# A change to a kernel

A Trainium2 kernel in Tile. Each change is traced through the code before it is run; then its result is given, and at the end why.

## The inputs

From the reference program:

~~~python
D_MODEL = 1024
BATCH = 1
SEQ = 256
DEPTH = 1
N_MIXERS = 3
N_LAYERS_A = len(range(0, DEPTH, N_MIXERS))
N_LAYERS_B = len(range(1, DEPTH, N_MIXERS))
N_LAYERS_C = len(range(2, DEPTH, N_MIXERS))
DEEPNORM_ALPHA = (2.0 * DEPTH) ** 0.25
DEEPNORM_BETA = (8.0 * DEPTH) ** -0.25
LN_EPS = 1e-5
A_HEADS = 8
A_HEAD_DIM = D_MODEL // A_HEADS
MOBA_BLOCK = 256
MOBA_TOPK = 3
MOBA_Q_CHUNK = 16
REL_BUCKETS = 32
REL_MAX_DIST = 128
B_GROUPS = 8
B_WIDTH = 2 * D_MODEL
B_CHUNK = 128
C_HEADS = 4
C_KEY_DIM = D_MODEL // 2
C_VAL_DIM = D_MODEL
C_DK = C_KEY_DIM // C_HEADS
C_DV = C_VAL_DIM // C_HEADS
C_GATE_RANK = 16
C_GATE_NORMALIZER = 16.0
C_CHUNK = 64
C_IN_WIDTH = 2 * C_KEY_DIM + 2 * C_VAL_DIM + C_GATE_RANK
N_EXPERTS = 32
TOP_K = 4
D_EXPERT = D_MODEL
SWIGLU_LIMIT = 7.0
SWIGLU_ALPHA = 1.702
MOE_ROW_BLOCK = 128
kernel_name = "hybrid_moba_gmlp_gla_moe_deepnorm"
_drawn_inputs = setup_inputs
def setup_inputs(seed: int = 0) -> dict:
    key = jax.random.key(seed)
    ks = jax.random.split(key, 23)
    f32 = jnp.float32
    D = D_MODEL
    def nrm(k, shape, scale):
        return jax.random.normal(k, shape, f32) * scale
    return {
        "x": nrm(ks[0], (BATCH, SEQ, D), 1.0),
        "rel_bias": nrm(ks[1], (REL_BUCKETS, A_HEADS), 0.5),
        "a_w_in": nrm(ks[2], (N_LAYERS_A, D, 3 * D), D ** -0.5),
        "a_w_out": nrm(ks[3], (N_LAYERS_A, D, D), D ** -0.5 * DEEPNORM_BETA),
        "b_w_in": nrm(ks[4], (N_LAYERS_B, D, 2 * B_WIDTH), D ** -0.5),
        "b_ln_g": 1.0 + nrm(ks[5], (N_LAYERS_B, B_WIDTH), 0.02),
        "b_ln_b": nrm(ks[6], (N_LAYERS_B, B_WIDTH), 0.02),
        "b_w_s": nrm(ks[7], (N_LAYERS_B, B_GROUPS, B_CHUNK, B_CHUNK), B_CHUNK ** -0.5),
        "b_b_s": 1.0 + nrm(ks[8], (N_LAYERS_B, B_GROUPS, B_CHUNK), 0.02),
        "b_w_out": nrm(ks[9], (N_LAYERS_B, B_WIDTH, D), B_WIDTH ** -0.5 * DEEPNORM_BETA),
        "c_w_in": nrm(ks[10], (N_LAYERS_C, D, C_IN_WIDTH), D ** -0.5),
        "c_w_gk_up": nrm(ks[11], (N_LAYERS_C, C_GATE_RANK, C_KEY_DIM), C_GATE_RANK ** -0.5),
        "c_b_gk": nrm(ks[12], (N_LAYERS_C, C_KEY_DIM), 0.1),
        "c_norm_g": 1.0 + nrm(ks[13], (N_LAYERS_C, C_DV), 0.02),
        "c_w_out": nrm(ks[14], (N_LAYERS_C, C_VAL_DIM, D), C_VAL_DIM ** -0.5 * DEEPNORM_BETA),
        "ln_g": 1.0 + nrm(ks[15], (DEPTH, 2, D), 0.02),
        "ln_b": nrm(ks[16], (DEPTH, 2, D), 0.02),
        "moe_w_router": nrm(ks[17], (DEPTH, D, N_EXPERTS), D ** -0.5),
        "moe_b_router": nrm(ks[18], (DEPTH, N_EXPERTS), 0.01),
        "moe_w_gate_up": nrm(ks[19], (DEPTH, N_EXPERTS, D, 2 * D_EXPERT), D ** -0.5),
        "moe_b_gate_up": nrm(ks[20], (DEPTH, N_EXPERTS, 2 * D_EXPERT), 0.01),
        "moe_w_down": nrm(ks[21], (DEPTH, N_EXPERTS, D_EXPERT, D), D_EXPERT ** -0.5 * DEEPNORM_BETA),
        "moe_b_down": nrm(ks[22], (DEPTH, N_EXPERTS, D), 0.01),
    }
def setup_inputs(seed=0):
    import zlib
    import numpy as np
    out = dict(_drawn_inputs(seed))
    spreads = {}
    factors = {'moe_b_router': 3.173, 'moe_b_gate_up': 8.0, 'moe_b_down': 8.0}
    for name, (base, spread) in spreads.items():
        noise = np.random.default_rng([zlib.crc32(name.encode()), seed]).standard_normal(out[name].shape)
        drawn = base * np.exp(spread * noise) if base else spread * noise
        out[name] = __import__('jax').numpy.asarray(drawn.astype(out[name].dtype))
    for name, factor in factors.items():
        out[name] = (out[name] * factor).astype(out[name].dtype)
    return out
~~~

## The kernel

This version passes the check below.

~~~python
import itertools
import math
from contextlib import ExitStack
import numpy as np
import concourse.bass as bass
import concourse.tile as tile
from concourse import mybir
from concourse._compat import with_exitstack
F32 = mybir.dt.float32
FR = mybir.dt.float32r
BF = mybir.dt.bfloat16
I32 = mybir.dt.int32
U32 = mybir.dt.uint32
AF = mybir.ActivationFunctionType
OP = mybir.AluOpType
AX = mybir.AxisListType
PSUM = bass.MemoryType.PSUM
DRAM = bass.MemoryType.DRAM
S, D, H, DH = 256, 1024, 8, 128
NE, TOPK = 32, 4
KT = D // 128
CAP = 64
OFF = 1000.0
ALPHA = 2.0 ** 0.25
EPS = 1e-5
LIMIT = 7.0
SW_ALPHA = 1.702
NEG = -1.0e30
BIG = 3.0e38
BUCKETS, MAX_DIST = 32, 128
W_SLOTS = 24
CONV = 3
C_ID, C_IOTA, C_E32, C_TRI, C_EV, C_CV, C_PM, C_LN = 0, 128, 256, 288, 416, 512, 608, 609
C_W = C_LN + 4 * KT
def shape_consts():
    c = np.zeros((128, C_LN), np.float32)
    c[:, C_ID:C_ID + 128] = np.eye(128)
    c[:, C_IOTA:C_IOTA + 128] = np.arange(128) % CAP - OFF
    c[:, C_E32:C_E32 + 32] = np.arange(32)
    c[:, C_TRI:C_TRI + 128] = np.triu(np.ones((128, 128)), 1)
    c[:, C_EV:C_EV + 96] = np.tile(np.arange(32), 3)
    c[:, C_CV:C_CV + 96] = np.repeat(CAP * np.arange(1, 4), 32)
    c[:, C_PM] = np.arange(128) % 32
    rel = np.arange(256)
    half = BUCKETS // 2
    nf = np.maximum(rel, 1).astype(np.float32)
    large = half + (np.log(nf / np.float32(half)) / np.float32(math.log(MAX_DIST / half))
                    * np.float32(BUCKETS - half)).astype(np.int32)
    bucket = np.where(rel < half, rel, np.minimum(large, BUCKETS - 1))
    onehot = (np.arange(BUCKETS)[:, None] == bucket[None, :]).astype(np.float32)
    return c, onehot
@with_exitstack
def tile_decoder_layer(ctx: ExitStack, tc, a, out):
    nc = tc.nc
    ctx.enter_context(tc.manual_schedule())
    cst = ctx.enter_context(tc.tile_pool(name="cst", bufs=1))
    wp = ctx.enter_context(tc.tile_pool(name="wp", bufs=W_SLOTS))
    dr = ctx.enter_context(tc.tile_pool(name="dr", bufs=1, space=DRAM))
    def small(name, w, p=128, dt=F32):
        return cst.tile([p, w], dt, name=name)
    c = small("c", C_W)
    posm = cst.tile([128, 2, NE], F32, name="posm")
    gates = cst.tile([128, 2, NE], F32, name="gates")
    om = small("om", 96)
    n_i = small("n_i", 1, dt=I32)
    ones = small("ones", 128)
    eps = small("eps", 1)
    ident = c[:, C_ID:C_ID + 128]
    iotam = c[:, C_IOTA:C_IOTA + 128]
    e32 = c[:, C_E32:C_E32 + 32]
    tri = c[:, C_TRI:C_TRI + 128]
    gbT = c[:, C_LN:C_LN + 4 * KT]
    used = [0]
    w_tiles = {}
    def slot(name, dt=F32):
        used[0] += 1
        assert used[0] <= W_SLOTS
        return wp.tile([128, 2048], dt, name=name, tag="w")
    def free_slots():
        return W_SLOTS - used[0]
    def drop(n=1):
        used[0] -= n
        prefetch()
    def source(key):
        kind, e, k = key
        if kind == "in":
            return a["w_in"][e, :, k * 4:(k + 1) * 4, :]
        if kind == "out":
            return a["w_out"][k * 256:(k + 1) * 256, :].rearrange("(k p) c -> p k c", k=2)
        if kind == "gu":
            return a["w_gu"][e, k * 128:(k + 1) * 128, :].rearrange("(o p) c -> p o c", o=1)
        return a["w_dn"][e, k * 256:(k + 1) * 256, :].rearrange("(k p) c -> p k c", k=2)
    ORDER = [0, 2, 1, 3, 4, 5]
    todo = [("in", b, i) for b in ORDER for i in range(2)] + [("out", 0, j) for j in range(4)]
    for e in range(NE):
        todo += [("gu", e, k) for k in range(KT)] + [("dn", e, j) for j in range(4)]
    todo.reverse()
    reserve = [W_SLOTS]
    def fetch(pieces=1):
        key = todo.pop()
        src = source(key)
        t = slot("w")
        k = src.shape[1]
        for i in range(pieces):
            ks = slice(i * k // pieces, (i + 1) * k // pieces)
            nc.sync.dma_start(t.rearrange("p (k c) -> p k c", k=k)[:, ks], src[:, ks])
        w_tiles[key] = t
    def prefetch():
        while todo and free_slots() > reserve[0]:
            fetch(1 if len(todo) > 1 else 2)
    def take(key):
        return w_tiles[key]
    def done(key):
        w_tiles.pop(key)
        drop()
    def split(key, hi_engine, pieces=2, between=None):
        w = take(key)
        hi, lo = slot("whi", FR), slot("wlo", FR)
        n = 2048 // pieces
        for i in range(pieces):
            s = slice(i * n, (i + 1) * n)
            hi_engine(hi[:, s], w[:, s])
            nc.vector.tensor_tensor(lo[:, s], w[:, s], hi[:, s].bitcast(F32), op=OP.subtract)
            if between:
                between(i)
        w_tiles["hi", key], w_tiles["lo", key] = hi, lo
        done(key)
    def done_split(key):
        done(("hi", key))
        done(("lo", key))
    def act_copy(o, i):
        nc.scalar.copy(o, i)
    HALVES = (slice(0, 512), slice(512, 1024))
    LAST = (slice(512, 768), slice(768, 1024))
    class Stats:
        def __init__(self, pool, tag, parts=2):
            self.st = pool.tile([128, parts, 6], F32, name=f"st_{tag}")
            self.t = pool.tile([128, 8], F32, name=f"rs_{tag}")
            self.mean, self.var, self.sd, self.v, self.u, self.rstd = (self.t[:, i:i + 1] for i in range(6))
        def add(self, i, r):
            nc.vector.bn_stats(self.st[:, i], r)
        def root(self):
            nc.vector.bn_aggr(self.t[:, 0:2], self.st.rearrange("p a b -> p (a b)"))
            nc.scalar.activation(self.sd, self.var, AF.Sqrt, bias=eps)
            nc.vector.tensor_scalar(self.v, self.var, EPS, None, op0=OP.add)
        def finish(self):
            y, u = self.rstd, self.u
            nc.vector.reciprocal(y, self.sd)
            nc.vector.scalar_tensor_tensor(u, y, y, self.v, op0=OP.mult, op1=OP.mult)
            nc.vector.tensor_scalar(u, u, -0.5, 1.5, op0=OP.mult, op1=OP.add)
            nc.vector.tensor_scalar(y, y, u, None, op0=OP.mult)
        def normal(self, r):
            for s in HALVES:
                nc.vector.tensor_scalar(r[:, s], r[:, s], self.mean, self.rstd, op0=OP.subtract, op1=OP.mult)
    hctx = ExitStack()
    hp = hctx.enter_context(tc.tile_pool(name="hp", bufs=1))
    pacc = hctx.enter_context(tc.tile_pool(name="pacc", bufs=4, space=PSUM))
    psc = hctx.enter_context(tc.tile_pool(name="psc", bufs=2, space=PSUM))
    p1 = hctx.enter_context(tc.tile_pool(name="p1", bufs=1, space=PSUM))
    xh, xl = (slot(n, FR).rearrange("p (k s) -> p k s", k=KT) for n in ("xh", "xl"))
    BT, QT, V = (slot(n) for n in ("BT", "QT", "V"))
    x, gb1, V = (t.rearrange("p (t d) -> p t d", t=2) for t in (BT, QT, V))
    BT, QT, KTt = (t.rearrange("p (h s) -> p h s", h=H) for t in (BT, QT, slot("KTt")))
    rb = hp.tile([32, H], F32, name="rb")
    oh = hp.tile([32, 256], F32, name="oh")
    rrow = hp.tile([H, 383], F32, name="rrow")
    router = hp.tile([128, KT + 1, NE], F32, name="router")
    wr, br = router[:, :KT], router[:, KT]
    oh_, ol_ = xh, xl
    xT = slot("xT")
    xT3 = xT.rearrange("p (k s) -> p k s", k=KT)
    key0 = todo.pop()
    w0 = slot("w")
    w_tiles[key0] = w0
    w03 = w0.rearrange("p (k c) -> p k c", k=4)
    X_PARTS = (slice(0, 1), slice(1, 4), slice(4, 8))
    for i in range(4):
        if i < 2:
            nc.sync.dma_start(xT3[:, X_PARTS[i]], a["xT"][:, X_PARTS[i]])
        nc.sync.dma_start(w03[:, i:i + 1], source(key0)[:, i:i + 1])
    nc.sync.dma_start(xT3[:, X_PARTS[2]], a["xT"][:, X_PARTS[2]])
    fetch(2)
    nc.sync.dma_start(rb, a["rel_bias"])
    nc.sync.dma_start(oh, a["onehot"])
    for _ in range(4):
        fetch()
    nc.vector.memset(ones, 1.0)
    nc.vector.memset(eps, EPS)
    warm = p1.tile([128, 512], F32, name="p_tp")
    for i in range(9):
        nc.tensor.matmul(warm[:, :128], ones, ones, start=i == 0, stop=i == 8)
    nc.vector.memset(rrow[:, 0:127], NEG)
    rd = dr.tile([H, 383], F32, name="rd")
    def rel_bias():
        pr = p1.tile([128, 512], F32, name="p_tp")
        nc.tensor.matmul(pr[:H, :256], rb, oh, start=True, stop=True)
        nc.vector.tensor_copy(rrow[:, 127:383], pr[:H, :256])
        nc.sync.dma_start(rd, rrow)
        fetch()
        nc.sync.dma_start(BT, bass.AP(tensor=rd.tensor, offset=rd.offset,
                                      ap=[[1, 128], [383, H], [1, S]]))
        nc.sync.dma_start(c, a["consts"])
        nc.sync.dma_start(router.rearrange("p k e -> p (k e)"), a["router"])
    def split_x(s):
        xhf, xlf = (t.rearrange("p k s -> p (k s)") for t in (xh, xl))
        act_copy(xhf[:, s], xT[:, s])
        nc.vector.tensor_tensor(xlf[:, s], xT[:, s], xhf[:, s].bitcast(F32), op=OP.subtract)
    split_x(slice(0, 256))
    split(key0, act_copy, 4, lambda i: split_x(slice(256 << i, 512 << i)) if i < 2 else None)
    split_x(slice(1024, 2048))
    drop()
    split(("in", ORDER[0], 1), act_copy, 4)
    chunks = [("in", b, i) for b in ORDER for i in range(2)] + [("out", 0, j) for j in range(4)]
    ahead = {k: n for k, n in zip(chunks, chunks[1:])}
    split_done = set(chunks[:2])
    def split_next(key):
        n = ahead.get(key)
        if n and n not in split_done:
            split_done.add(n)
            split(n, act_copy)
    def parts(key, k):
        return tuple(take((p, key)).rearrange("p (k c) -> p k c", k=k) for p in ("hi", "lo"))
    open_ps = {}
    def proj_qk(blk, i):
        key = ("in", blk, i)
        if i == 0:
            banks = [(pacc, "acc")] * 4 if blk != ORDER[1] else [(psc, "sc")] * 2 + [(p1, "p_tp"), (p1, "ov")]
            open_ps[blk] = [pool.tile([128, 512], F32, name=name) for pool, name in banks]
        ps = open_ps[blk]
        wh, wl = parts(key, 4)
        for k in range(4):
            for j in range(4):
                js = slice(j * 128, (j + 1) * 128)
                kk = i * 4 + k
                o = ps[j][:, :S]
                nc.tensor.matmul(o, wh[:, k, js], xh[:, kk, :], start=kk == 0, stop=False)
                nc.tensor.matmul(o, wh[:, k, js], xl[:, kk, :], start=False, stop=False)
                nc.tensor.matmul(o, wl[:, k, js], xh[:, kk, :], start=False, stop=kk == KT - 1)
        done_split(key)
    def evac(blk, dst):
        ps = open_ps[blk]
        if blk < 4:
            h0 = (blk % 2) * 4
            for j in range(4):
                (nc.scalar.copy if j % 2 else nc.vector.tensor_copy)(dst[:, h0 + j, :], ps[j][:, :S])
        else:
            c0 = (blk % 2) * 512
            nc.scalar.copy(V[:, 0, c0:c0 + 512], ps[0])
            nc.vector.tensor_copy(V[:, 1, c0:c0 + 512], ps[1])
    def proj_v(blk, i):
        key = ("in", blk, i)
        if i == 0:
            open_ps[blk] = [pacc.tile([128, 512], F32, name="acc") for _ in range(2)]
        ps = open_ps[blk]
        wh, wl = parts(key, 4)
        for k in range(4):
            for t in range(2):
                ts = slice(t * 128, (t + 1) * 128)
                kk = i * 4 + k
                nc.tensor.matmul(ps[t], xh[:, kk, ts], wh[:, k, :], start=kk == 0, stop=False)
                nc.tensor.matmul(ps[t], xh[:, kk, ts], wl[:, k, :], start=False, stop=False)
                nc.tensor.matmul(ps[t], xl[:, kk, ts], wh[:, k, :], start=False, stop=kk == KT - 1)
        done_split(key)
    P = {}
    SC = DH ** -0.5
    SPANS = ((0, 128), (128, 384))
    def scores(hh):
        ps = psc.tile([128, 512], F32, name="sc")
        nc.tensor.matmul(ps[:, 0:128], QT[:, hh, 0:128], KTt[:, hh, 0:128], start=True, stop=True)
        nc.tensor.matmul(ps[:, 128:384], QT[:, hh, 128:256], KTt[:, hh, :], start=True, stop=True)
        P[hh] = ps
    def softmax(hh):
        ps = P[hh]
        p = hp.tile([128, 384], F32, name="p", bufs=3)
        st = hp.tile([128, 8], F32, name="sst", bufs=3)
        for t, (lo, hi) in enumerate(SPANS):
            nc.vector.scalar_tensor_tensor(p[:, lo:hi], ps[:, lo:hi], SC, BT[:, hh, :hi - lo][:, ::-1],
                                           op0=OP.mult, op1=OP.add)
        for t, (lo, hi) in enumerate(SPANS):
            nc.vector.tensor_reduce(st[:, t:t + 1], p[:, lo:hi], axis=AX.X, op=OP.max, negate=True)
        for t, (lo, hi) in enumerate(SPANS):
            nc.scalar.activation(p[:, lo:hi], p[:, lo:hi], AF.Exp, bias=st[:, t:t + 1],
                                 accum_out=st[:, 2 + t:3 + t])
        P[hh] = p, st
    def softmax_norm(hh):
        p, st = P[hh]
        nc.vector.reciprocal(st[:, 4:6], st[:, 2:4])
        for t, (lo, hi) in enumerate(SPANS):
            nc.vector.tensor_scalar(p[:, lo:hi], p[:, lo:hi], st[:, 4 + t:5 + t], None, op0=OP.mult)
    one_bank = itertools.cycle(("p_tp", "ov"))
    def p_transpose(hh):
        p, st = P.pop(hh)
        ps = p1.tile([128, 512], F32, name=next(one_bank))
        for i in range(3):
            s = slice(i * 128, (i + 1) * 128)
            nc.tensor.transpose(ps[:, s], p[:, s], ident)
        nc.scalar.copy(QT[:, hh, :], ps[:, :256])
        nc.scalar.copy(KTt[:, hh, :128], ps[:, 256:384])
    def pv(hh):
        ps = psc.tile([128, 512], F32, name="sc") if hh % 2 else p1.tile([128, 512], F32, name=next(one_bank))
        d0 = hh * 128
        nc.tensor.matmul(ps[:, 0:256], V[:, 0, d0:d0 + 128], QT[:, hh, :], start=True, stop=False)
        nc.tensor.matmul(ps[:, 128:256], V[:, 1, d0:d0 + 128], KTt[:, hh, :128], start=False, stop=True)
        nc.scalar.copy(oh_[:, hh, :], ps[:, 0:256])
        nc.vector.tensor_tensor(ol_[:, hh, :], ps[:, 0:256], oh_[:, hh, :].bitcast(F32), op=OP.subtract)
    score_at = {4: [0], 5: [1], 6: [2], 7: [3], 8: [4, 5], 9: [6], 10: [7]}
    trans_at = {6: [0], 7: [1], 8: [2], 9: [3], 10: [4, 5], 11: [6, 7]}
    for n in range(12):
        blk, i = ORDER[n // 2], n % 2
        last = n == 11
        if not last:
            split_next(("in", blk, i))
        if n == 1:
            rel_bias()
            reserve[0] = CONV
            prefetch()
        for hh in score_at.get(n - 1, []):
            softmax(hh)
        if last:
            for hh in score_at.get(n - 1, []):
                softmax_norm(hh)
            split_next(("in", blk, i))
        (proj_qk if blk < 4 else proj_v)(blk, i)
        if i == 1:
            evac(blk, QT if blk < 2 else KTt)
        if not last:
            for hh in score_at.get(n - 1, []):
                softmax_norm(hh)
        for hh in score_at.get(n, []):
            scores(hh)
        for hh in trans_at.get(n, []):
            p_transpose(hh)
    nc.gpsimd.dma_start(x, a["x"].rearrange("(t p) d -> p t d", p=128))
    for hh in range(8):
        pv(hh)
    split_next(("out", 0, 0))
    reserve[0] = 3
    drop(2)
    nc.gpsimd.dma_start(gb1[:, 0, :], a["ln_g"][0:1, :].to_broadcast([128, D]))
    nc.gpsimd.dma_start(gb1[:, 1, :], a["ln_b"][0:1, :].to_broadcast([128, D]))
    M = small("M", 2 * NE).rearrange("p (t e) -> p t e", t=2)
    lg = small("lg", 2 * (NE + 4)).rearrange("p (t e) -> p t e", t=2)
    nc.vector.memset(lg[:, :, NE:], BIG)
    m8 = small("m8", 16).rearrange("p (t e) -> p t e", t=2)
    nc.scalar.preload_act_table(AF.Sqrt)
    stats = [Stats(hp, f"a{t}", 2 + t) for t in range(2)]
    o_ps = {t: [(s, pacc.tile([128, 512], F32, name="acc")[:, :s.stop - s.start]) for s in HALVES[:2 - t] + LAST[:t]]
            for t in range(2)}
    o_ps[1].append((LAST[1], p1.tile([128, 512], F32, name="p_tp")[:, :256]))
    def out_part(j, t, cbs):
        wo = parts(("out", 0, j), 2)
        ts = slice(t * 128, (t + 1) * 128)
        for q in range(2):
            hh = 2 * j + q
            wh, wl = (w[:, q] for w in wo)
            for s, ps in (o_ps[t][cb] for cb in cbs):
                nc.tensor.matmul(ps, oh_[:, hh, ts], wh[:, s], start=hh == 0, stop=False)
                nc.tensor.matmul(ps, oh_[:, hh, ts], wl[:, s], start=False, stop=False)
            for s, ps in (o_ps[t][cb] for cb in cbs):
                nc.tensor.matmul(ps, ol_[:, hh, ts], wh[:, s], start=False, stop=hh == H - 1)
    def residual(t, cb):
        s, ps = o_ps[t][cb]
        rc = h[:, t, s]
        nc.vector.scalar_tensor_tensor(rc, x[:, t, s], ALPHA, ps, op0=OP.mult, op1=OP.add)
        stats[t].add(cb, rc)
    def norm_T(t, matmuls=None):
        pts = [psc.tile([128, 512], F32, name="sc") for _ in range(2)]
        for kk in range(KT):
            nc.tensor.transpose(pts[kk // 4][:, kk % 4 * 128:(kk % 4 + 1) * 128], h[:, t, kk * 128:(kk + 1) * 128],
                                ident)
        if matmuls:
            matmuls()
        for q in range(2):
            for k in range(4):
                kk = q * 4 + k
                o, i = hT[:, kk, t * 128:(t + 1) * 128], pts[q][:, k * 128:(k + 1) * 128]
                g, b = gbT[:, kk:kk + 1], gbT[:, KT + kk:KT + kk + 1]
                if t == 1 and q:
                    nc.vector.tensor_scalar(o, i, g, b, op0=OP.mult, op1=OP.add)
                else:
                    nc.scalar.activation(o, i, AF.Identity, scale=g, bias=b)
    def gain(t):
        for s in HALVES:
            nc.gpsimd.tensor_tensor(h[:, t, s], h[:, t, s], gb1[:, 0, s], op=OP.mult)
            nc.gpsimd.tensor_tensor(h[:, t, s], h[:, t, s], gb1[:, 1, s], op=OP.add)
    for j in range(2):
        split_next(("out", 0, j))
        if j == 1:
            split_next(("out", 0, 2))
            reserve[0] = 0
        for t in range(2):
            out_part(j, t, range(2 + t))
        if j == 0:
            for p in ("hi", "lo"):
                w_tiles.pop((p, ("out", 0, j)))
            used[0] -= 2
            h, hT = slot("h").rearrange("p (t d) -> p t d", t=2), slot("hT").rearrange("p (k s) -> p k s", k=KT)
        else:
            done_split(("out", 0, j))
    out_part(2, 0, (0, 1))
    out_part(3, 0, (0,))
    residual(0, 0)
    out_part(3, 0, (1,))
    residual(0, 1)
    stats[0].root()
    stats[0].finish()
    stats[0].normal(h[:, 0])
    out_part(2, 1, (0, 1, 2))
    done_split(("out", 0, 2))
    out_part(3, 1, (0,))
    residual(1, 0)
    norm_T(0)
    gain(0)
    out_part(3, 1, (1,))
    residual(1, 1)
    out_part(3, 1, (2,))
    used[0] -= 2
    biases, first = slot("biases"), slot("first")
    bgu, bdn, gT = biases[:NE], biases[NE:2 * NE, :D], biases[NE:2 * NE, D:D + S]
    nc.sync.dma_start(bgu, a["b_gu"])
    nc.sync.dma_start(bdn, a["b_dn"])
    bgu = bgu.rearrange("p (q c) -> p q c", q=4)
    done_split(("out", 0, 3))
    residual(1, 2)
    drop()
    stats[1].root()
    stats[1].finish()
    stats[1].normal(h[:, 1])
    lg_ps = [p1.tile([128, 512], F32, name=n) for n in ("ov", "p_tp")]
    def logits(t):
        for k in range(KT):
            nc.tensor.matmul(lg_ps[t][:, :NE], hT[:, k, t * 128:(t + 1) * 128], wr[:, k, :],
                             start=k == 0, stop=k == KT - 1)
    def top_experts(t):
        g, rest = lg[:, t], hp.tile([128, NE + 4], F32, name="rest")
        nc.vector.tensor_tensor(g[:, :NE], lg_ps[t][:, :NE], br, op=OP.add)
        nc.vector.max(m8[:, t], g)
        nc.vector.match_replace(rest, m8[:, t], g, -BIG)
        nc.vector.tensor_tensor(M[:, t], g[:, :NE], rest[:, :NE], op=OP.not_equal)
    def positions(t):
        pp = p1.tile([128, 512], F32, name="ov")
        for i in range(t + 1):
            nc.tensor.matmul(pp[:, :NE], (tri if i == t else ones), M[:, i], start=i == 0, stop=i == t)
        return pp
    def read_positions(t, pp):
        nc.vector.scalar_tensor_tensor(posm[:, t], M[:, t], -OFF, pp[:, :NE], op0=OP.mult, op1=OP.add)
    def pair_onehots(e, OH, t):
        shape = [128, t.stop - t.start, 2, CAP]
        io = iotam[:, None, :].rearrange("p o (s c) -> p o s c", s=2).to_broadcast(shape)
        po = posm[:, t, e:e + 2][:, :, :, None].to_broadcast(shape)
        nc.vector.tensor_tensor(OH[:, t], io, po, op=OP.is_equal)
    def first_gather(t, between=None):
        for q in range(2):
            if q and between:
                between()
            ps = pacc.tile([128, 512], F32, name="acc")
            for k in range(4):
                kk = q * 4 + k
                nc.tensor.matmul(ps[:, k * 128:(k + 1) * 128], h[:, t, kk * 128:(kk + 1) * 128],
                                 OH[:, t].rearrange("p s c -> p (s c)"), start=True, stop=True)
            d, ps = xg[:, q * 4:q * 4 + 4, :], ps.rearrange("p (k c) -> p k c", k=4)
            if t == 0:
                nc.scalar.copy(d, ps)
            else:
                nc.vector.tensor_tensor(d, d, ps, op=OP.add)
    def gate_weights(t):
        E = small(f"E{t}", NE)
        zs = small(f"zs{t}", 4)
        nc.vector.tensor_scalar(zs[:, 0:1], m8[:, t, 4:5], -1.0, None, op0=OP.mult)
        nc.scalar.activation(E, lg[:, t, :NE], AF.Exp, bias=zs[:, 0:1])
        nc.vector.scalar_tensor_tensor(E, E, 1.0, M[:, t], op0=OP.mult, op1=OP.mult,
                                       accum_out=zs[:, 1:2])
        nc.vector.reciprocal(zs[:, 2:3], zs[:, 1:2])
        nc.vector.tensor_scalar(gates[:, t], E, zs[:, 2:3], None, op0=OP.mult)
    OH = first[:, :256].rearrange("p (t s c) -> p t s c", t=2, s=2)
    xg = first[:, 512:1536].rearrange("p (k c) -> p k c", k=KT)
    logits(0)
    top_experts(0)
    pp = []
    norm_T(1, lambda: pp.append(positions(0)))
    gain(1)
    logits(1)
    read_positions(0, pp[0])
    pair_onehots(0, OH, slice(0, 1))
    top_experts(1)
    drop()
    first_gather(0, lambda: read_positions(1, positions(1)))
    pair_onehots(0, OH, slice(1, 2))
    first_gather(1)
    hctx.close()
    drop()
    mp = ctx.enter_context(tc.tile_pool(name="mp", bufs=1, reuse_waits="tile"))
    pm = ctx.enter_context(tc.tile_pool(name="pm", bufs=1, space=PSUM, reuse_waits="tile"))
    def tp_tile():
        return pm.tile([128, 512], F32, name="tp", bufs=3)
    def pair_gates(e, OH):
        Gd = mp.tile([128, 2, 2, 2, CAP], F32, name="Gd")
        for s in range(2):
            gb = gates[:, :, e + s:e + s + 1].to_broadcast([128, 2, CAP])
            for cb in range(2):
                nc.vector.tensor_tensor(Gd[:, cb, :, s ^ cb, :], OH[:, :, s, :], gb, op=OP.mult)
        return Gd
    def pair_gather(OH):
        xg = mp.tile([128, KT, 2 * CAP], F32, name="xg")
        def quarter(q):
            ps = tp_tile()
            for k in range(4):
                kk = q * 4 + k
                for t in range(2):
                    nc.tensor.matmul(ps[:, k * 128:(k + 1) * 128], h[:, t, kk * 128:(kk + 1) * 128],
                                     OH[:, t].rearrange("p s c -> p (s c)"), start=t == 0, stop=t == 1)
            nc.scalar.copy(xg[:, q * 4:q * 4 + 4, :], ps.rearrange("p (k c) -> p k c", k=4))
        return xg, quarter
    def stage1(xg, chunk, onehot_e, after):
        hgu = [pm.tile([128, 512], F32, name=n) for n in ("hg", "hu")]
        for i in range(2):
            for s in range(2):
                nc.tensor.matmul(hgu[i][s * 64:(s + 1) * 64], onehot_e, bgu[:, 2 * i + s, :],
                                 start=True, stop=False)
        for k in range(KT):
            w = chunk(k)
            for i in range(2):
                for s in range(2):
                    q = 2 * i + s
                    nc.tensor.matmul(hgu[i][s * 64:(s + 1) * 64], xg(k), w[:, q * 512:(q + 1) * 512],
                                     start=False, stop=k == KT - 1)
            after(k)
        return hgu
    def swiglu(hgu):
        g7, sg, u7 = act3
        nc.vector.tensor_scalar(g7, hgu[0], LIMIT, None, op0=OP.min)
        nc.scalar.activation(sg, g7, AF.Sigmoid, scale=SW_ALPHA)
        nc.vector.tensor_scalar(u7, hgu[1], LIMIT, -LIMIT, op0=OP.min, op1=OP.max)
        nc.vector.tensor_tensor(g7, g7, sg, op=OP.mult)
        nc.vector.scalar_tensor_tensor(u7, u7, 1.0, g7, op0=OP.add, op1=OP.mult)
        return u7
    def act_T(act):
        ps = tp_tile()
        for j in range(4):
            nc.tensor.transpose(ps[:, j * 128:(j + 1) * 128], act[:, j * 128:(j + 1) * 128], ident)
        nc.scalar.copy(aT, ps.rearrange("p (j s c) -> p j s c", j=4, s=2))
    def stage2(aT, chunk, swap, Y, after, apart=False):
        banks = [pm.tile([128, 512], F32, name=n) for n in (("yp", "hg") if apart else ("yp",))]
        y_ps = [banks[s * apart][s * 64:(s + 1) * 64] for s in range(2)]
        for j in range(4):
            w = chunk(j).rearrange("p (k c) -> p k c", k=2)
            for k in range(2):
                kk = 2 * j + k
                for s in range(2):
                    nc.tensor.matmul(y_ps[s], aT[:, kk % 4, kk // 4, :],
                                     w[:, k, HALVES[s ^ swap]], start=kk == 0, stop=kk == KT - 1)
            after(j)
        for s, copy in enumerate((nc.scalar.copy, nc.vector.tensor_copy if apart else nc.scalar.copy)):
            copy(Y[s * 64:(s + 1) * 64, s ^ swap, :], y_ps[s])
    def pair_slots_T(Gd, GT=None):
        ps = tp_tile()
        for cb in range(2):
            for t in range(2):
                i = 2 * cb + t
                nc.tensor.transpose(ps[:, i * 128:(i + 1) * 128],
                                    Gd[:, cb, t].rearrange("p s c -> p (s c)"), ident)
        if GT is None:
            GT = mp.tile([128, 2, 2, 128], F32, name="GT")
        nc.scalar.copy(GT, ps.rearrange("p (b t c) -> p b t c", b=2, t=2))
        return GT
    def add_acc(t, cb, po):
        d = acc[:, t, HALVES[cb]]
        nc.vector.tensor_tensor(d, po, d, op=OP.add)
    def pair_scatter(GT, Y, t):
        for cb in range(2):
            po = pm.tile([128, 512], F32, name="o", bufs=2)
            nc.tensor.matmul(po, GT[:, cb, t, :], Y[:, cb, :], start=True, stop=True)
            add_acc(t, cb, po)
    def start_acc():
        ps = tp_tile()
        for t in range(2):
            nc.tensor.matmul(ps[NE:2 * NE, t * 128:(t + 1) * 128], gates[:, t], ident, start=True, stop=True)
        nc.scalar.copy(gT, ps[NE:2 * NE, :256])
        for t in range(2):
            for cs in HALVES:
                po = pm.tile([128, 512], F32, name="o", bufs=2)
                nc.tensor.matmul(po, gT[:, t * 128:(t + 1) * 128], bdn[:, cs], start=True, stop=True)
                nc.vector.scalar_tensor_tensor(acc[:, t, cs], h[:, t, cs], ALPHA, po,
                                               op0=OP.mult, op1=OP.add)
    def overflow_list():
        cn = tp_tile()
        for t in range(2):
            nc.tensor.matmul(cn[:, :NE], ones, M[:, t], start=t == 0, stop=t == 1)
        cnt = small("cnt", NE)
        nc.scalar.copy(cnt, cn[:, :NE])
        fl = small("fl", 96)
        one96 = small("one96", 96)
        nc.vector.memset(one96, 1.0)
        nc.vector.tensor_tensor(fl.rearrange("p (k e) -> p k e", k=3),
                                cnt[:, None, :].to_broadcast([128, 3, NE]),
                                c[:, C_CV:C_CV + 96].rearrange("p (k e) -> p k e", k=3), op=OP.is_gt)
        nc.vector.tensor_tensor_scan(om, one96, fl, 0.0, op0=OP.mult, op1=OP.add)
        nc.vector.tensor_copy(n_i, om[:, 95:96])
        nc.vector.tensor_tensor(om, om, fl, op=OP.mult)
    def spread_gain(parts):
        pss = []
        for i in parts:
            pss.append(tp_tile())
            for k in range(4):
                kk = 4 * i + k
                nc.tensor.matmul(pss[-1][:, k * 128:(k + 1) * 128], ones, diagonals[:, kk * 128:(kk + 1) * 128],
                                 start=True, stop=True)
        for i, ps in zip(parts, pss):
            nc.scalar.copy(gb2[:, i * 512:(i + 1) * 512], ps)
    def more_blocks():
        bufs = itertools.cycle([slot("lw") for _ in range(4)])
        spare = slot("spare")
        Y2 = spare[:, :1024].rearrange("p (b c) -> p b c", b=2)
        GT2 = spare[:, 1024:1536].rearrange("p (b t c) -> p b t c", b=2, t=2)
        itn = small("itn", 1)
        nc.vector.memset(itn, 1.0)
        n_reg = nc.values_load(n_i[0:1, 0:1], min_val=0, max_val=15,
                               skip_runtime_bounds_check_because="1024 choices fill at most 15 further blocks")
        with tc.For_i(0, n_reg, 1):
            ev = mp.tile([128, 96], F32, name="ev")
            ec = mp.tile([128, 2], F32, name="ec")
            for i, col in enumerate((C_EV, C_CV)):
                nc.vector.scalar_tensor_tensor(ev, om, itn, c[:, col:col + 96], op0=OP.is_equal, op1=OP.mult,
                                               accum_out=ec[:, i:i + 1])
            nc.vector.tensor_scalar(itn, itn, 1.0, None, op0=OP.add)
            ei = mp.tile([128, 1], I32, name="ei")
            nc.vector.tensor_copy(ei, ec[:, 0:1])
            e_reg = nc.values_load(ei[0:1, 0:1], engines=[mybir.EngineType.SP], min_val=0, max_val=NE - 1,
                                   skip_runtime_bounds_check_because="a sum of one expert's number at most")
            one_e = mp.tile([128, NE], F32, name="one_e")
            nc.vector.tensor_scalar(one_e, e32, ec[:, 0:1], None, op0=OP.is_equal)
            pg = mp.tile([128, 4], F32, name="pg")
            scr = mp.tile([128, NE], F32, name="scr")
            for t in range(2):
                nc.vector.scalar_tensor_tensor(scr, posm[:, t], 1.0, one_e, op0=OP.mult, op1=OP.mult,
                                               accum_out=pg[:, t:t + 1])
                nc.vector.scalar_tensor_tensor(scr, gates[:, t], 1.0, one_e, op0=OP.mult, op1=OP.mult,
                                               accum_out=pg[:, 2 + t:3 + t])
            nc.vector.tensor_scalar(pg[:, 0:2], pg[:, 0:2], ec[:, 1:2], None, op0=OP.subtract)
            sel_e = mp.tile([NE, 1], F32, name="sel_e")
            nc.vector.tensor_scalar(sel_e, c[:NE, C_PM:C_PM + 1], ec[:NE, 0:1], None, op0=OP.is_equal)
            OH = mp.tile([128, 2, 2, CAP], F32, name="OH")
            Gd = mp.tile([128, 2, 2, 2, CAP], F32, name="Gd")
            for t in range(2):
                for s in range(2):
                    nc.vector.tensor_scalar(OH[:, t, s], iotam[:, :CAP], pg[:, t:t + 1], None, op0=OP.is_equal)
                    for cb in range(2):
                        nc.vector.tensor_scalar(Gd[:, cb, t, s], iotam[:, :CAP], pg[:, t:t + 1], pg[:, 2 + t:3 + t],
                                                op0=OP.is_equal, op1=OP.mult)
            xg, quarter = pair_gather(OH)
            quarter(0)
            quarter(1)
            def load(key_src, k):
                t = next(bufs)
                nc.sync.dma_start(t.rearrange("p (k c) -> p k c", k=k), key_src)
                return t
            def gu_chunk(k):
                return load(a["w_gu"][bass.ds(e_reg, 1), k * 128:(k + 1) * 128, :].rearrange("o p c -> p o c"), 1)
            def dn_chunk(j):
                return load(a["w_dn"][bass.ds(e_reg, 1), j * 256:(j + 1) * 256, :]
                            .rearrange("o (k p) c -> p (o k) c", k=2), 2)
            hgu = stage1(lambda k: xg[:, k, :CAP], gu_chunk, sel_e.to_broadcast([NE, CAP]), lambda k: None)
            act = swiglu(hgu)
            GT = pair_slots_T(Gd, GT2)
            act_T(act)
            stage2(aT, dn_chunk, 0, Y2, lambda j: None)
            for t in range(2):
                for cb in range(2):
                    po = pm.tile([128, 512], F32, name="o", bufs=2)
                    q = slice(cb * 64, (cb + 1) * 64)
                    nc.tensor.matmul(po, GT[q, cb, t, :], Y2[q, cb, :], start=True, stop=True)
                    add_acc(t, cb, po)
    for t in range(2):
        gate_weights(t)
    nc.scalar.preload_act_table(AF.Sigmoid)
    Gd = pair_gates(0, OH)
    GT = Y = acc = None
    reserve[0] = 3
    for p in range(NE // 2):
        ahead_pair = p + 1 < NE // 2
        Y_old = Y
        for s in range(2):
            e = 2 * p + s
            look_ahead = ahead_pair and s == (p > 0)
            hgu = stage1(lambda k: xg[:, k, s * CAP:(s + 1) * CAP], lambda k: take(("gu", e, k)),
                         ident[:NE, e:e + 1].to_broadcast([NE, CAP]), lambda k: done(("gu", e, k)))
            if look_ahead:
                OH = mp.tile([128, 2, 2, CAP], F32, name="OH")
                pair_onehots(2 * p + 2, OH, slice(0, 2))
            if e == 0:
                acts = slot("acts")
                act3 = [acts[:, i * 512:(i + 1) * 512] for i in range(3)]
                aT = acts[:, 1536:].rearrange("p (j s c) -> p j s c", j=4, s=2)
                Ys = slot("Ys").rearrange("p (i b c) -> p i b c", i=2, b=2)
                reserve[0] = 1
            elif e == 1:
                acc = slot("acc").rearrange("p (t d) -> p t d", t=2)
                reserve[0] = 0
            act = swiglu(hgu)
            Y = Ys[:, p % 2]
            if GT is not None:
                pair_scatter(GT, Y_old, s)
            elif e == 1:
                start_acc()
                drop()
            if e == 2:
                overflow_list()
            if look_ahead:
                xg_next, quarter = pair_gather(OH)
                quarter(0)
                if not s:
                    quarter(1)
            act_T(act)
            if s:
                GT = pair_slots_T(Gd)
                if ahead_pair:
                    if look_ahead:
                        quarter(1)
                    xg = xg_next
                    Gd = pair_gates(e + 1, OH)
            if e == NE - 2:
                gb2, diagonals = slot("gb2"), slot("diagonals")
                for kk in range(2 * KT):
                    nc.vector.tensor_scalar(diagonals[:, kk * 128:(kk + 1) * 128], ident,
                                            gbT[:, 2 * KT + kk:2 * KT + kk + 1], None, op0=OP.mult)
                spread_gain(range(3))
            stage2(aT, lambda j: take(("dn", e, j)), s, Y, lambda j: done(("dn", e, j)), apart=e == NE - 1)
    spread_gain(range(3, 4))
    more_blocks()
    nc.scalar.preload_act_table(AF.Sqrt)
    sm = [mp.tile([128, 8], F32, name=f"sm{t}") for t in range(2)]
    sq = slot("sq")[:, :D]
    def mean_neg(t):
        for cb in range(2):
            po = pm.tile([128, 512], F32, name="o", bufs=2)
            nc.tensor.matmul(po, GT[:, cb, t, :], Y[:, cb, :], start=True, stop=True)
            d = acc[:, t, HALVES[cb]]
            nc.vector.scalar_tensor_tensor(d, po, 1.0, d, op0=OP.mult, op1=OP.add,
                                           accum_out=sm[t][:, cb:cb + 1])
        nc.vector.tensor_scalar(sm[t][:, 2:3], sm[t][:, 0:1], sm[t][:, 1:2], -1.0 / D, op0=OP.add, op1=OP.mult)
    def variance(t):
        nc.scalar.activation(sq, acc[:, t], AF.Square, bias=sm[t][:, 2:3], accum_out=sm[t][:, 3:4])
        nc.scalar.activation(sm[t][:, 4:5], sm[t][:, 3:4], AF.Sqrt, scale=1.0 / D, bias=eps)
    def centre(t, s, on_vector=False):
        d, m, g = acc[:, t, s], sm[t][:, 2:3], gb2[:, :D][:, s]
        if on_vector:
            nc.vector.scalar_tensor_tensor(d, d, m, g, op0=OP.add, op1=OP.mult)
        else:
            nc.scalar.activation(d, d, AF.Identity, bias=m)
            nc.gpsimd.tensor_tensor(d, d, g, op=OP.mult)
    def inverse_root(t):
        ss, sd, v, y, u = (sm[t][:, i:i + 1] for i in range(3, 8))
        nc.vector.tensor_scalar(v, ss, 1.0 / D, EPS, op0=OP.mult, op1=OP.add)
        nc.vector.reciprocal(y, sd)
        nc.vector.scalar_tensor_tensor(u, y, y, v, op0=OP.mult, op1=OP.mult)
        nc.vector.tensor_scalar(u, u, -0.5, 1.5, op0=OP.mult, op1=OP.add)
        nc.vector.tensor_scalar(y, y, u, None, op0=OP.mult)
    def finish(t, s):
        o = h[:, t, s]
        nc.vector.scalar_tensor_tensor(o, acc[:, t, s], sm[t][:, 6:7], gb2[:, D:][:, s],
                                       op0=OP.mult, op1=OP.add)
        nc.sync.dma_start(out[t * 128:(t + 1) * 128, s], o)
    lo, hi = HALVES
    mean_neg(0)
    variance(0)
    centre(0, hi)
    mean_neg(1)
    variance(1)
    centre(1, lo)
    centre(0, lo, on_vector=True)
    inverse_root(0)
    finish(0, lo)
    finish(0, hi)
    centre(1, hi, on_vector=True)
    inverse_root(1)
    finish(1, hi)
    finish(1, lo)
def kernel(**inputs):
    import concourse.bacc as bacc
    from concourse.bass_utils import run_bass_kernel_spmd
    def arr(name):
        return np.asarray(inputs[name])
    x = arr("x")[0]
    consts, onehot = shape_consts()
    w_in = arr("a_w_in")[0].reshape(KT, 128, 6, 512).transpose(2, 1, 0, 3)
    arrays = {
        "x": x,
        "xT": x.T.reshape(KT, 128, S).transpose(1, 0, 2),
        "rel_bias": arr("rel_bias"),
        "w_in": w_in,
        "w_out": arr("a_w_out")[0],
        "ln_g": arr("ln_g")[0],
        "ln_b": arr("ln_b")[0],
        "router": np.concatenate([arr("moe_w_router")[0].reshape(KT, 128, NE).transpose(1, 0, 2).reshape(128, -1),
                                  np.broadcast_to(arr("moe_b_router"), (128, NE))], axis=1),
        "w_gu": arr("moe_w_gate_up")[0],
        "b_gu": arr("moe_b_gate_up")[0],
        "w_dn": arr("moe_w_down")[0],
        "b_dn": arr("moe_b_down")[0],
        "consts": np.concatenate([consts] + [arr(n)[0, i].reshape(KT, 128).T
                                             for i in range(2) for n in ("ln_g", "ln_b")], axis=1),
        "onehot": onehot,
    }
    arrays = {f"in_{k}": np.ascontiguousarray(v) for k, v in arrays.items()}
    nc = bacc.Bacc("TRN2", target_bir_lowering=False, num_devices=1)
    aps = {k[3:]: nc.dram_tensor(k, v.shape, mybir.dt.from_np(v.dtype), kind="ExternalInput").ap()
           for k, v in arrays.items()}
    out = nc.dram_tensor("out_0", (S, D), F32, kind="ExternalOutput").ap()
    with tile.TileContext(nc) as tc:
        tile_decoder_layer(tc, aps, out)
    res = run_bass_kernel_spmd(nc, [arrays], core_ids=[0])
    return res.results[0]["out_0"].reshape(1, S, D)
~~~

## The check

Each version is built for the chip and then run in the instruction-level simulator with its race detector on. The run must end, and the outputs must be finite and agree with the reference within bounds. A version can fail by a data race, a semaphore race, a deadlock, NaN or inf, wrong values, a read of memory that it has not written, or a refusal by the build. The simulator fills memory that was never written with NaN and refuses most reads of bytes that still belong to an earlier tile. Tile gives a tile its slot at its first write; tiles of one tag take their slots in the order in which the code first writes them, while other ready work may be reordered; a deadlock over slots is found when the kernel is built.

## Change 1, to the kernel above

~~~diff
--- before.py
+++ after.py
@@ -597,15 +597,13 @@
         nc.vector.tensor_tensor_scan(om, one96, fl, 0.0, op0=OP.mult, op1=OP.add)
         nc.vector.tensor_copy(n_i, om[:, 95:96])
         nc.vector.tensor_tensor(om, om, fl, op=OP.mult)
-    def spread_gain(parts):
-        pss = []
-        for i in parts:
-            pss.append(tp_tile())
+    def spread_gain():
+        for i in range(4):
+            ps = tp_tile()
             for k in range(4):
                 kk = 4 * i + k
-                nc.tensor.matmul(pss[-1][:, k * 128:(k + 1) * 128], ones, diagonals[:, kk * 128:(kk + 1) * 128],
+                nc.tensor.matmul(ps[:, k * 128:(k + 1) * 128], ones, diagonals[:, kk * 128:(kk + 1) * 128],
                                  start=True, stop=True)
-        for i, ps in zip(parts, pss):
             nc.scalar.copy(gb2[:, i * 512:(i + 1) * 512], ps)
     def more_blocks():
         bufs = itertools.cycle([slot("lw") for _ in range(4)])
@@ -723,9 +721,8 @@
                 for kk in range(2 * KT):
                     nc.vector.tensor_scalar(diagonals[:, kk * 128:(kk + 1) * 128], ident,
                                             gbT[:, 2 * KT + kk:2 * KT + kk + 1], None, op0=OP.mult)
-                spread_gain(range(3))
             stage2(aT, lambda j: take(("dn", e, j)), s, Y, lambda j: done(("dn", e, j)), apart=e == NE - 1)
-    spread_gain(range(3, 4))
+    spread_gain()
     more_blocks()
     nc.scalar.preload_act_table(AF.Sqrt)
     sm = [mp.tile([128, 8], F32, name=f"sm{t}") for t in range(2)]
~~~

### Trace

1. The diff has two hunks.
   - Hunk 1: `spread_gain` loses its `parts` argument and its list `pss`. It loops `i` over 0..3, and each trip takes one `tp` tile, issues four matmuls from `diagonals`, and makes one scalar copy into `gb2`.
   - Hunk 2: the call `spread_gain(range(3))` at `e == NE - 2` goes. The sixteen vector writes of `diagonals` stay.
   - Also in hunk 2: the call after the pair loop, formerly for part 3 only, now does all four parts.
   - Touched: PSUM tag `tp` (`bufs=3`), and the SBUF tiles `gb2` and `diagonals` of tag `w`. No explicit semaphore is written.

2. Does the new loop cover the same columns?
   - Trip i=0: kk = 0..3 reads `diagonals[:, 0:512]` and fills ps columns 0:512. The copy writes `gb2[:, 0:512]`.
   - Trip i=2: kk = 8..11 reads columns 1024:1536, and the copy writes 1024:1536.
   - Trip i=3: kk = 12..15 reads 1536:2048, and the copy writes 1536:2048.
   - All 2048 columns of `gb2` are written once. `gb2[:, :D]` is the gain (kk 0..7 from `gbT` columns 16..23) and `gb2[:, D:]` the bias (columns 24..31). `C_LN` holds 4*KT = 32 columns in the order g0, b0, g1, b1, so 2*KT starts at g1. The mapping is unchanged.

3. Each matmul computes `ones.T @ diagonals block`. Both operands are [128,128] F32 in SBUF, and the output is 128 fp32 columns of a 2 KiB bank. The four of a trip all use `start=True` on disjoint column ranges of one bank. The Trainium skill's PSUM page states that `first_mm` clears has_written bits and not data. No matmul accumulates after another here, so columns 0:128 survive the later three starts. The copy then reads all 512 written columns.

4. Could the `tp` ring of three tiles stall or be overwritten?
   - Trips 0, 1 and 2 may take three slots. Trip 3 needs the slot of trip 0 (or of another released tile).
   - The reader of trip 0 is `nc.scalar.copy(gb2[:, 0:512], ps)`, issued in the same trip, ahead of trip 3's matmuls. That copy waits only on trip 0's matmuls and on the slot for `gb2`, so no wait runs backwards.
   - Before trip 0 the latest `tp` tiles are those of `act_T(act)` and `pair_slots_T(Gd)` at e=31, whose scalar copies are already issued. No cycle forms.

5. What about PSUM space and bank conflicts? Pool `pm` holds `tp` x3, `hg`, `hu`, `yp` and `o` x2, which makes 8 banks, and the diff adds no tag. At e=31 `apart` puts the second half of stage 2 in `hg`. `spread_gain` touches only `tp`, so `hg` and `yp` are not shared with it. Within one `tp` tile, TensorE writes and ScalarE reads are ordered by the tile dependency.

6. Does `gb2` now get its slot at a worse moment?
   - `slot("gb2")` and `slot("diagonals")` are still called at e=30, so `used` rises by the same two and the assert sees the same count.
   - The first write of `gb2` moves from e=30 to after the pair loop. `diagonals` is still first written at e=30.
   - Does any `w` tile get its first write between? That would need a fetch from `todo`.

7. Counting fetches around e=30:
   - Persistent tiles there are `h`, `biases`, `acts`, `Ys` and `acc`. `hT`, `first` and the temporary ones have been dropped from the count, which `drop()` tracks.
   - With `gb2` and `diagonals` that is about 7. The weights remaining after e=30's stage 1 are 4 `dn` of e=30 and 12 of e=31, 16 in all. The sum of 23 fits in 24, so all pending chunks are fetched by then with `reserve[0] = 0`. Hence `todo` is empty and no later fetch comes.
   - Even if one did, the count already reserves a place for `gb2`.

8. At the end of the loop all 16 weight tiles have their last readers issued, so `gb2` waits at most for a stage 2 or stage 1 matmul already in the PE queue. Those matmuls depend on `xg` or `aT` and on DMAs, not on `gb2`. After it come four `lw`, `spare` and `sq`: 7 + 6 = 13 of 24 slots. A slot deadlock is not available.

9. Does a longer wait on `diagonals` expose it to reuse? Its last reader was already after the loop, in the old `spread_gain(range(3, 4))`, so its release point does not move. Its sixteen vector writes cover kk 0..15, all 2048 columns, before any matmul reads them. Each waits on vector through the tile dependency.

10. Who reads `gb2`, and when? `centre` takes `gb2[:, :D][:, s]` and `finish` takes `gb2[:, D:][:, s]`, both after `more_blocks()`. The call `spread_gain()` precedes `more_blocks()`, so the writes stand outside and ahead of the dynamic loop and run once. Inside `For_i` neither `gb2` nor `diagonals` is used. GpSimd reads `gb2` from SBUF, not PSUM, so the operand stays legal.

11. The removal at e=30 leaves `stage2` of e=30 directly after the vector writes of `diagonals`. `stage2` reads `aT`, written by `act_T`'s scalar copy. No wait of `stage2` depended on the removed matmuls. `pair_slots_T` and `act_T` at e=31 find `tp` slots freer than before.

12. Weighing: coverage, the `tp` rotation, the slot order of tag `w` and the readers all close. The riskiest new access is the first write of `gb2` moved past the pair loop, and it is closed by the unchanged `gb2, diagonals = slot("gb2"), slot("diagonals")` count and the call placed ahead of `more_blocks()`. The trip 3 reuse of a `tp` bank closes on the copy inside the trip. The forecast is a correct run, with some work moved to the tail.

Verdict before the run: it passes the check (chance of passing: 96 in 100).

### Result

The version passed the check.

## Why change 1 passed

A near version deadlocked:

~~~text
DeadlockException: Deadlock detected!
Tile tp_5087 (needed by I-5039, BassTileLoopBlock from kernel.py::621) is waiting for a slot of tag 'tp' (without tag= or offset=, a tile's tag is its name) of pool 'pm' (bufs=3); only 1 of that tag's slots is held (by tp_5020), but this control-flow block can't start until as many are free as its body uses.
If the tiles on a line above must be live at the same time, raise bufs= for their tag or give some of them another tag.
  line 812, in kernel: with tile.TileContext(nc) as tc:
~~~

From that version to this one:

~~~diff
--- before.py
+++ after.py
@@ -598,15 +598,11 @@
         nc.vector.tensor_copy(n_i, om[:, 95:96])
         nc.vector.tensor_tensor(om, om, fl, op=OP.mult)
-    def spread_gain(parts):
-        pss = []
-        for i in parts:
-            pss.append(tp_tile())
+    def spread_gain():
+        for i in range(4):
+            ps = tp_tile()
             for k in range(4):
                 kk = 4 * i + k
-                nc.tensor.matmul(pss[-1][:, k * 128:(k + 1) * 128], ones, diagonals[:, kk * 128:(kk + 1) * 128],
+                nc.tensor.matmul(ps[:, k * 128:(k + 1) * 128], ones, diagonals[:, kk * 128:(kk + 1) * 128],
                                  start=True, stop=True)
-        return pss
-    def take_gain(parts, pss):
-        for i, ps in zip(parts, pss):
             nc.scalar.copy(gb2[:, i * 512:(i + 1) * 512], ps)
     def more_blocks():
@@ -726,9 +722,7 @@
                     nc.vector.tensor_scalar(diagonals[:, kk * 128:(kk + 1) * 128], ident,
                                             gbT[:, 2 * KT + kk:2 * KT + kk + 1], None, op0=OP.mult)
-                take_gain(range(3), spread_gain(range(3)))
             stage2(aT, lambda j: take(("dn", e, j)), s, Y, lambda j: done(("dn", e, j)), apart=e == NE - 1)
-    last_gain = spread_gain([3])
+    spread_gain()
     more_blocks()
-    take_gain([3], last_gain)
     nc.scalar.preload_act_table(AF.Sqrt)
     sm = [mp.tile([128, 8], F32, name=f"sm{t}") for t in range(2)]
~~~

The change could most easily have broken at the edge of `with tc.For_i(0, n_reg, 1):`. The loop body requests four `tp` tiles (`quarter(0)`, `quarter(1)`, `pair_slots_T(Gd, GT2)`, `act_T(act)`) from a tag with `bufs=3`, so it uses all three slots. The rule comes from the message: the block "can't start until as many are free as its body uses".

The near version ran `last_gain = spread_gain([3])` before `more_blocks()` and `take_gain([3], last_gain)` after it. The reader of that tile, the copy into `gb2`, stood behind the loop. One slot stayed held (the message names `tp_5020`), two were free, and the loop block I-5039 waited for a third. The held tile could be released only by a copy that came after the block.

In this version `nc.scalar.copy(gb2[:, i * 512:(i + 1) * 512], ps)` sits inside the trip, and `spread_gain()` stands wholly before `more_blocks()`. All four tiles have their last reader ahead of the loop, so every `tp` slot can be freed. The original kernel had the same protection, because its `spread_gain(range(3, 4))` also copied before `more_blocks()`. The near version's failure arose in the build, so no program reached a chip.

The trace in hindsight. The forecast was right. Step 4 decided most of it: it placed each trip's copy in the same trip, which frees the tile. Step 10 added that the call precedes `more_blocks()`. Neither joined the two into the condition at the loop's edge, that three `tp` slots must be free when the `For_i` block starts. Step 12 ranked the first write of `gb2` as the riskiest access, while the near version failed on a `tp` tile held across the loop. Recounted: 5 + 2 + 16 = 23 slots at e = 30, 13 of 24 after the loop's setup with `sq`, and 8 PSUM banks. The build settles the doubt on `w` slots, and the simulator's pass settles the doubt on `gb2` coverage for this build, not for the chip.

To carry over. When a copy out of a PSUM ring is moved around a Tile dynamic loop, count the tiles of that tag whose last reader falls after the loop, and check that the remaining slots cover what the loop body uses.
